# A change to a kernel

A Trainium2 kernel in raw Bass. Each change is traced through the code before it is run; then its result is given, and at the end why.

## The inputs

From the reference program:

~~~python
D_MODEL = 1024
BATCH = 1
SEQ = 128
DEPTH = 2
DEC_BATCH = 1
DEC_SEQ = 256
PAST_LEN = 128
GRID_W = 64
EPS = 1e-6
SSD_HEADS = 16
SSD_HEAD_DIM = 64
D_INNER = SSD_HEADS * SSD_HEAD_DIM
SSD_GROUPS = 2
HEADS_PER_GROUP = SSD_HEADS // SSD_GROUPS
SSD_STATE = 128
SSD_CONV = 3
SSD_CHUNK = 128
CONV_CH = D_INNER + 2 * SSD_GROUPS * SSD_STATE
MLA_HEADS = 16
Q_LORA = 384
KV_LORA = 256
QK_NOPE = 64
ROPE_DIM = 32
V_DIM = 64
ROPE_THETA = 10000.0
Q_BLOCK = 128
ATTN_SCALE = (QK_NOPE + ROPE_DIM) ** -0.5
FFT_GROUPS = 4
FFT_GROUP_W = 256
FFT_W = FFT_GROUPS * FFT_GROUP_W
D_FF = 2816
FFN_CONV = 3
N_BRANCH = 3
OFF_XBC = D_INNER
OFF_DT = OFF_XBC + CONV_CH
OFF_QD = OFF_DT + 2 * SSD_HEADS
OFF_KVD = OFF_QD + Q_LORA
OFF_FFT = OFF_KVD + KV_LORA + ROPE_DIM
IN_COLS = OFF_FFT + FFT_W
kernel_name = "hybrid_ssd_mla_fnet_diffusion_step"
~~~

The reference program's inputs, by name, type and shape:

~~~text
x_prompt: float32 [1, 128, 1024]
x_sample: float32 [1, 256, 1024]
cache_ckv: float32 [1, 2, 128, 256]
cache_kpe: float32 [1, 2, 128, 32]
state_ssm: float32 [1, 2, 2, 16, 64, 128]
c: float32 [1, 1024]
c_ctx: float32 [1024]
w_ada: float32 [2, 1024, 6144]
b_ada: float32 [2, 6144]
g_pre_mix: float32 [2, 1024]
g_post_mix: float32 [2, 1024]
g_pre_ffn: float32 [2, 1024]
g_post_ffn: float32 [2, 1024]
w_in: float32 [2, 1024, 4288]
w_gate: float32 [2, 1024, 3072]
b_gate: float32 [2, 3072]
w_o: float32 [2, 1024, 1024]
conv_ssd_w: float32 [2, 3, 1536]
conv_ssd_b: float32 [2, 1536]
dt_bias: float32 [2, 2, 16]
a_log: float32 [2, 2, 16]
d_skip: float32 [2, 16]
g_ssd_norm: float32 [2, 1024]
w_ssd_out: float32 [2, 1024, 1024]
g_q_norm: float32 [2, 384]
w_q_up: float32 [2, 384, 1536]
g_kv_norm: float32 [2, 256]
w_kv_up: float32 [2, 256, 2048]
w_mla_out: float32 [2, 1024, 1024]
w_fft_out: float32 [2, 1024, 1024]
w_up: float32 [2, 1024, 5632]
conv_ffn_w: float32 [2, 3, 5632]
conv_ffn_b: float32 [2, 5632]
w_down: float32 [2, 2816, 1024]
~~~

## The kernel

This version passes the check below. Parts that the changes do not touch are left out, as marked.

~~~python
from contextlib import ExitStack
import numpy as np
import concourse.bass as bass
from concourse import mybir
F32 = mybir.dt.float32
F32R = mybir.dt.float32r
BF16 = mybir.dt.bfloat16
ALU = mybir.AluOpType
ACT = mybir.ActivationFunctionType
AX = mybir.AxisListType
P = 128
LAYERS = 2
CTX, LAT, PAST = 128, 256, 128
T = CTX + LAT
KEYS = T + PAST
D = 1024
DB = D // P
# ... lines 18 to 29 left out
EPS = 1e-6
# ... lines 31 to 38 left out
for _name, _count in (("proj", 18), ("z", 8), ("out_ssd", 16), ("heads0", 8), ("heads1", 8),
                      ("out_mla", 16), ("f", 8), ("out_fft", 16), ("w_o", 8),
                      ("up0", 22), ("down0", 11), ("up1", 22), ("down1", 11)):
    STAGES[_name] = (TILES, _count)
    TILES += _count
TURNS = TILES // RING
assert TILES % RING == 0
SIDE = 12
SIDE_TILES = 4
SIDE_ARRIVED = [16, 16, 32, 32, 64, 64, 80, 80, 96, 96, 112, 112]
PARAMS = {}
N_PARAMS = 0
for _name, _count in (("b_ada", 48), ("g_pre_mix", 8), ("g_post_mix", 8), ("g_pre_ffn", 8), ("g_post_ffn", 8),
                      ("b_gate", 24), ("conv_w", 36), ("conv_b", 12), ("ffn_w", 132), ("ffn_b", 44),
                      ("d_skip", 8), ("g_ssd", 8), ("g_q", 3), ("g_kv", 2), ("dt_bias", 32), ("a_log", 32)):
    PARAMS[_name] = (N_PARAMS, _count)
# ... lines 55 to 61 stand in the diff
N_KEPT = CONSTS["dft_ch"][0]
N_DFT = N_CONSTS - N_KEPT
class Signal:
    def __init__(self, sem, per_layer):
        self.sem, self.per_layer = sem, per_layer
    def at(self, layer, n):
        return layer * self.per_layer + n
NORM_BLOCKS = (DB, KVB, QB, DB, DB, DB, DB)
DOWN_ORDER = (7, 0, 1, 2, 3, 4, 5, 6)
DVE_LINKS = 57
def build_program(nc, a_x, a_cond, a_state, a_ckv, a_kpe, a_params, a_consts, a_weights, a_ada,
                  o_x, o_ckv, o_kpe, o_state):
    ctx = ExitStack()
    with ctx:
        def sb(name, shape, dt=F32):
            return ctx.enter_context(nc.sbuf_tensor(name, shape, dt))
        def sem(name):
            return ctx.enter_context(nc.semaphore(name))
        def signal(name, per_layer):
            return Signal(sem(name), per_layer)
        consts = sb("consts", [P, N_KEPT])
        params = sb("params", [P, N_PARAMS])
        raw = sb("raw", [P, RING, 1024])
# ... lines 85 to 93 stand in the diff
        in_hi = sb("in_hi", [P, DB * T + KVB * KEYS + QB * T], F32R)
        in_lo = sb("in_lo", [P, DB * T + KVB * KEYS + QB * T], F32R)
        y_hi, y_lo = (v[:, 0:FF_H * T].rearrange("p (k n) -> p k n", k=FF_H) for v in (in_hi, in_lo))
        kvq_hi, kvq_lo = (v[:, DB * T:] for v in (in_hi, in_lo))
        wide = sb("wide", [P, DB, T])
        mix = sb("mix", [P, DB, T])
        root = sb("root", [P, T])
        rstd = sb("rstd", [P, T])
        conv = sb("conv", [P, AHEAD, T])
        gate = sb("gate", [P, T])
        gated = sb("gated", [P, T])
# ... lines 105 to 111 stand in the diff
            v = region[:, at:at + n]
            names = [chr(97 + i) for i in range(len(shape))]
            if len(shape) == 1:
                return v
            return v.rearrange(f"p ({' '.join(names)}) -> p {' '.join(names)}",
# ... lines 117 to 123 stand in the diff
        b_tok = view(4608, [CHUNKS, 256])
        cb = view(5376, [CHUNKS * 2, P])
        kpe_raw = region[:, 6144:6144 + CTX]
        xdt = view(6912, [2, D])
        decay = view(8960, [2 * HALF, P])
        h_state = view(8960, [2, D])
        x_end = view(6912, [2, D])
        off_tok = view(6912, [2, D])
        xs_tok = mix[:, :, :].rearrange(tok_major).rearrange("p (c n) -> p c n", c=CHUNKS)
        wide_tok = wide[:, :, :].rearrange(tok_major).rearrange("p (c n) -> p c n", c=CHUNKS)
        ctx_states = wide_tok
        scaled = wide_tok[:, 2, :]
        q_t = view(0, [HALF, T])
        k_t = view(3072, [HALF, KEYS])
        v_tok = view(7168, [4, HALF // 2, 3, HD])
        prob_t = view(10240, [2, PROB])
        rot = conv
        f_ch = view(0, [CHUNKS, GROUPS, 512])
        dft = view(12288 - N_DFT, [N_DFT])
        dts = sb("dts", [P, 9, CHUNKS * 32])
        dta_parts = sb("dta_parts", [P, 3, CHUNKS * 32], BF16)
        tri_bf = sb("tri_bf", [P, 2, P], BF16)
        far_bf = sb("far_bf", [P, 2, P], BF16)
        ident_bf = sb("ident_bf", [P, P], BF16)
        dt_t = gated[0:32, :]
# ... lines 149 to 154 stand in the diff
        def param(name, i=0, n=1):
            at = PARAMS[name][0]
            return params[:, at + i:at + i + n]
        ident = const("ident")
        ones = const("ones")
        tri = [const("tri")[:, 0:P], const("tri")[:, P:2 * P]]
        dft_ch = const("dft_ch").rearrange("p (k n) -> p k n", k=2)
# ... lines 162 to 167 stand in the diff
        q_lo = kvq_lo[:, KVB * KEYS:].rearrange("p (k n) -> p k n", k=QB)
        loaded = sem("loaded")
        stored = sem("stored")
        arrived = [Signal(sem(f"arrived{j}"), 16 * TURNS) for j in range(RING)]
        hi_made = signal("hi_made", TILES)
        lo_made = signal("lo_made", TILES)
        used = signal("used", TILES)
        taken = signal("taken", TILES)
        ready = sem("ready")
        cond_ready = sem("cond_ready")
        pool_marks, pe_marks, dve_marks = sem("pool_marks"), sem("pe_marks"), sem("dve_marks")
        squares = signal("squares", sum(NORM_BLOCKS))
        added = signal("added", 2 * (DB - 1))
        sums = signal("sums", 7)
        roots = signal("roots", 7)
# ... lines 183 to 189 stand in the diff
        h_value = signal("h_value", 2 * DB)
        h_latent = signal("h_latent", 2 * DB)
        h_hi_made = signal("h_hi_made", 2 * DB)
        h_lo_made = signal("h_lo_made", 2 * DB)
        kvq_value = signal("kvq_value", 5)
        kvq_hi_made = signal("kvq_hi_made", 5)
        kvq_lo_made = signal("kvq_lo_made", 5)
        y_value = signal("y_value", 2 * DB)
        y_hi_made = signal("y_hi_made", 4 * DB + FF_B)
        y_lo_made = signal("y_lo_made", 4 * DB + FF_B)
        conv_mid = signal("conv_mid", XBC_B + 2 * FF_B)
        conv_left = signal("conv_left", XBC_B + 2 * FF_B)
        conv_done = signal("conv_done", XBC_B + 2 * FF_B)
# ... lines 203 to 279 left out
        def anew(eng, L):
            number = eng.alloc_register()
            eng.reg_mov(number, L)
            return eng.snap(number, min_val=0, max_val=LAYERS - 1)
# ... lines 284 to 296 left out
        def dt_turn(pe, L):
            pe.wait_ge(misc_copied.sem, misc_copied.at(L, 1))
            settle(pe, pe_marks)
            for c in range(CHUNKS):
                m = pe.transpose(ps[:, 6, c * 32:(c + 1) * 32], dt_t[:, c * P:(c + 1) * P], ident[0:32, 0:32])
            m.then_inc(dt_turned.sem, 1)
        def cumulate(pe, L):
            pe.wait_ge(dt_ready.sem, dt_ready.at(L, 1))
            dta = dts[:, 1, :].rearrange("p (c d h) -> p c d h", c=CHUNKS, d=2)
            for d in range(2):
                pe.matmul(acum_ps[:, d * 48:(d + 1) * 48], tri[d], dta[:, :, d, :], start=True, stop=True)
            pe.matmul(acum_ps[:, 96:192], ones, dts[:, 1, :], start=True, stop=True).then_inc(acum_sums.sem, 1)
        TOKEN_ORDER = [(2, 0), (0, 3), (1, 0)]
        def ssd(pe, L):
            for n, (c, at) in enumerate(TOKEN_ORDER):
# ... lines 312 to 315 left out
                if n == 1:
                    pe.wait_ge(rows_out.sem, rows_out.at(L, 5))
                cols = slice(c * P, (c + 1) * P)
                for b in range(10):
                    m = pe.transpose(flat[:, at + b * P:at + (b + 1) * P], xbc[:, b, cols], ident)
# ... lines 321 to 371 left out
            for c in range(2):
                for b in range(DB):
                    m = pe.transpose(ps[:, 2 * c + b // 4, b % 4 * P:(b % 4 + 1) * P], off_tok[:, c, b * P:(b + 1) * P],
                                     ident)
# ... lines 376 to 391 left out
        def attention(pe, L, half, product, weights, tile_in):
            t0 = STAGES[f"heads{half}"][0]
            for i in range(4):
# ... lines 395 to 398 left out
                for hh in range(2):
                    m = product(ps[:, 2 * (t % AHEAD) + hh, 0:T],
                                [(*weights(t, hh * QB + kk), q_hi[:, kk, :], q_lo[:, kk, :]) for kk in range(QB)])
                m.then_inc(used.sem, 1)
            for i in range(2):
                t = t0 + 4 + i
                tile_in(L, t)
                for b in range(2):
                    m = product(ps[:, 2 * (t % AHEAD) + b, :],
                                [(*weights(t, b * KVB + kk), ckv_hi[:, kk, :], ckv_lo[:, kk, :]) for kk in range(KVB)])
                m.then_inc(used.sem, 1)
            for i in range(2):
                t = t0 + 6 + i
                tile_in(L, t)
                for s in range(KEYS // P):
                    cols = slice(s * P, (s + 1) * P)
                    parts = []
                    for kk in range(KVB):
                        wh, wl = weights(t, 0, n=256, at=kk * 256)
                        parts.append((ckv_hi[:, kk, cols], ckv_lo[:, kk, cols], wh, wl))
# ... lines 419 to 433 left out
            def maxima(h):
                pe.wait_ge(maxed.sem, maxed.at(L, base + h + 1))
                for qt in range(CHUNKS):
                    m = pe.matmul(ps[96:97, 6, qt * P:(qt + 1) * P], stat[:, 3 * (h % 2) + qt:3 * (h % 2) + qt + 1], ident,
# ... lines 438 to 472 left out
        def fourier(pe, L):
            pe.wait_ge(f_ready.sem, f_ready.at(L, DB))
            pe.wait_ge(dft_in.sem, dft_in.at(L, 16))
            for i in range(CHUNKS * GROUPS):
# ... lines 477 to 479 left out
                for kk in range(2):
                    m = pe.matmul(ps[:, 4 + i % 4, :], wide[:, 2 * g + kk, c * P:(c + 1) * P], dft_ch[:, kk, :],
                                  start=(kk == 0), stop=(kk == 1))
# ... lines 483 to 561 left out
        def ssd_act(L, act):
            def token_major(n):
# ... lines 564 to 566 left out
                act.activation(xs_tok[:, c, :], flat[:, at:at + 1024], ACT.Copy)
                act.activation(b_tok[:, c, :], flat[:, at + 1024:at + 1280], ACT.Copy).then_inc(tok_ready.sem, 1)
            token_major(0)
            act.wait_ge(kvq_value.sem, kvq_value.at(L, 5))
            for k in range(QB):
                act.activation(q_hi[:, k, :], low[:, KVB + k, :], ACT.Copy).then_inc(kvq_hi_made.sem, 1)
# ... lines 573 to 579 left out
            for n in range(2):
                act.wait_ge(states_made.sem, states_made.at(L, n + 1))
                act.activation(ctx_states[:, n, :], flat[:, n * 1024:(n + 1) * 1024], ACT.Copy)\
# ... lines 583 to 595 left out
        def attention_act(L, act, refill, half):
            t0 = STAGES[f"heads{half}"][0]
            for i in range(4):
                t = t0 + i
                refill(L, t, t // RING, t % RING)
                act.activation(q_t[0:64, 2 * i:2 * i + 2, :], ps[0:64, 2 * (t % 2):2 * (t % 2) + 2, 0:T], ACT.Copy)\
                   .then_inc(q_plain.sem, 1)
            for i in range(2):
                t = t0 + 4 + i
                refill(L, t, t // RING, t % RING)
                act.activation(k_t[0:64, 4 * i:4 * i + 4:2, :], ps[0:64, 2 * (t % 2):2 * (t % 2) + 2, :], ACT.Copy)\
                   .then_inc(k_even.sem, 1)
            for i in range(2):
# ... lines 609 to 611 left out
                for s in range(4):
                    m = act.activation(v_tok[:, s, 2 * i:2 * i + 2, 0:3:2, :],
                                       flat[:, b * 512 + s * 256:b * 512 + (s + 1) * 256]
                                       .rearrange("p (h e n) -> p h e n", h=2, e=2), ACT.Copy)
# ... lines 616 to 620 left out
            def max_row(h):
                act.wait_ge(max_turned.sem, max_turned.at(L, base + h + 1))
                act.activation(q_t[96:97, h, :], ps[96:97, 6, 0:T], ACT.Copy, scale=-1.0).then_inc(max_in.sem, 1)
# ... lines 624 to 637 left out
        def o_hi(L, b):
            nc.scalar.wait_ge(o_ready.sem, o_ready.at(L, 2 * b + 2))
            nc.scalar.activation(y_hi[:, b, :], wide[:, b, :], ACT.Copy).then_inc(y_hi_made.sem, 1)
# ... lines 641 to 788 left out
        def attention_dve(L, dve, link, split, tick_taken, half):
            t0 = STAGES[f"heads{half}"][0]
            for i in range(4):
# ... lines 792 to 798 left out
                dve.tensor_tensor(rot[64:96, :, :], ps[96:128, b:b + 2, 0:T], repeat(rope[96:128, :], 2), ALU.mult)\
                   .then_inc(q_rot.sem, 1)
                dve.tensor_tensor(q_t[64:96, 2 * i:2 * i + 2, :], ps[64:96, b:b + 2, 0:T], repeat(rope[64:96, :], 2),
# ... lines 802 to 820 left out
            def maxima(h):
                dve.wait_ge(scored.sem, scored.at(L, base + h + 1))
                at = 3 * (h % 2)
                dve.tensor_reduce(stat[:, at:at + 1], ps[:, 0, 0:CTX], AX.X, ALU.max)
                dve.tensor_reduce(stat[:, at + 1:at + 3], flat[:, CTX:CTX + 2 * T].rearrange("p (i n) -> p i n", i=2),
# ... lines 826 to 852 left out
        def _(sp):
            total = LAYERS * TILES
# ... lines 855 to 865 left out
        def _(pool):
            pool.dma_start(cond[:, :, :], a_cond).then_inc(loaded, 16)
            pool.dma_start(consts[:, :], a_consts[:, 0:N_KEPT]).then_inc(loaded, 16)
            pool.dma_start(x[:, :, :], a_x).then_inc(loaded, 16)
            def side_load(L, g):
# ... lines 871 to 880 left out
                if g in (4, 5):
                    pool.dma_start(side_three[g], a_ada[L, g, :, 0:3072]).then_inc(into, 16)
                    pool.dma_start(side_last, a_ada[L, g, :, 3072:4096]).then_inc(into, 16)
                else:
                    pool.dma_start(side_slot[g % 2], a_ada[L, g].rearrange("p (i n) -> p i n", i=SIDE_TILES))\
                        .then_inc(into, 16)
            with pool.Fori(0, LAYERS) as L:
# ... lines 888 to 929 left out
                for g in range(6, SIDE):
                    side_load(L, g)
            pool.wait_ge(x_ready.sem, x_ready.at(LAYERS, DB))
            pool.dma_start(o_x, x[:, :, :]).then_inc(stored, 16)
            pool.wait_ge(stored, 16 * (2 * LAYERS + 1))
            pool.wait_ge(state_out.sem, LAYERS * 32)
            for j in range(AHEAD):
                pool.wait_ge(arrived[j].sem, 16 * (LAYERS * TURNS + 1))
        @block.tensor
        def _(pe):
# ... lines 940 to 952 left out
            def tile_product(t, j, hi, lo, parts=None, banks=2):
                for kk in range(DB):
                    if parts:
                        pe.wait_ge(parts[0].sem, parts[1] + kk)
                    m = product(ps[:, tile_bank(j, banks), 0:T], [(*weights(j, kk), hi[:, kk, :], lo[:, kk, :])],
                                first=(kk == 0), last=(kk == DB - 1))
# ... lines 959 to 967 left out
            def added_sum(L, which):
                pe.wait_ge(added.sem, added.at(L, (which + 1) * (DB - 1)))
                pe.matmul(ps[:, 7, 0:T], ones, mix[:, 0, :], start=True, stop=True).then_inc(sums.sem, 1)
            def norm_sum(L, n, sq, order=None):
                blocks = NORM_BLOCKS[n - 1]
                order = order or range(blocks)
                for i in range(blocks):
                    pe.wait_ge(squares.sem, squares_at(L, n, i + 1))
                    m = pe.matmul(ps[:, 7, 0:T], ones, sq[:, order[i], :], start=(i == 0), stop=(i == blocks - 1))
                    if i == blocks - 1:
                        m.then_inc(sums.sem, 1)
            def out_project(L, stage, branch):
                def body(t, turn, j, k):
                    tile_in(L, t)
                    first = isinstance(k, int) and k == 1
                    tile_product(t, j, *((h_hi, h_lo) if j % 2 == 0 else (y_hi, y_lo)),
# ... lines 984 to 1009 stand in the diff
            pe.wait_ge(side_used.sem, 2)
            with pe.Fori(0, LAYERS) as L:
                side(L, 0)
# ... lines 1013 to 1021 stand in the diff
                side(L, 4)
                norm_sum(L, 3, mix[:, KVB + QB:, :])
# ... lines 1024 to 1032 stand in the diff
                out_project(L, "out_mla", 1)
                project(L, "f", h_hi, h_lo)
                fourier(pe, L)
# ... lines 1036 to 1053 stand in the diff
                        pe.wait_ge(cols_taken.sem, cols_taken.at(L, 5))
                    pe.wait_ge(taken.sem, taken.at(L, STAGES[f"down{half}"][0] + AHEAD))
                    def down(t, turn, j, k, half=half):
                        pe.wait_ge(lo_made.sem, lo_made.at(L, t + 1))
                        pe.wait_ge(y_lo_made.sem, y_lo_made.at(L, 4 * DB + half * FF_H + 1 + k))
                        for b in range(DB):
                            wh, wl = weights(j, b)
                            m = product(ps[:, b, 0:T], [(wh, wl, y_hi[:, k, :], y_lo[:, k, :])],
                                        first=(k == 0), last=(k == FF_H - 1))
                        m.then_inc(used.sem, 1)
                    t0 = STAGES[f"down{half}"][0]
                    for k in range(FF_H):
                        down(t0 + k, (t0 + k) // RING, (t0 + k) % RING, k)
# ... lines 1067 to 1073 stand in the diff
                act.wait_ge(used.sem, used.at(L, t + 1))
                nxt = (j + AHEAD) % RING
                act.wait_ge(arrived[nxt].sem, arrived[nxt].at(L, 16 * (turn + (j + AHEAD) // RING + 1)))
# ... lines 1077 to 1085 stand in the diff
                act.wait_ge(sums.sem, sums.at(L, n))
                act.activation(root[:, :], ps[:, 7, 0:T], ACT.Sqrt, scale=1.0 / width, bias=eps[:, 0:1])\
                   .then_inc(roots.sem, 1)
            def modulate(L, which):
                def hi(k):
                    n = which * DB + k + 1
                    act.wait_ge(h_value.sem, h_value.at(L, n))
                    act.wait_ge(h_latent.sem, h_latent.at(L, n))
                    act.activation(h_hi[:, k, :], wide[:, k, :], ACT.Copy).then_inc(h_hi_made.sem, 1)
                for k in range(DB):
                    act.wait_ge(scaled_by.sem, scaled_by.at(L, 2 * which * DB + k + 1))
                    if k == 0:
                        act.wait_ge(cols_used.sem, cols_used.at(L, which + 1))
                    act.activation(wide[:, k, CTX:T], wide[:, k, CTX:T], ACT.Identity,
                                   scale=coef[:, 3 * which, k, 1:2], bias=coef[:, 3 * which + 1, k, 1:2])\
                       .then_inc(h_latent.sem, 1)
# ... lines 1102 to 1111 stand in the diff
            with act.Fori(0, LAYERS) as L:
                for k in range(DB):
# ... lines 1114 to 1121 stand in the diff
                modulate(L, 0)
                def centre(L, j, w_name, b_name, k):
                    act.activation(conv[:, j % 2, :], ps[:, tile_bank(j, 4), 0:T], ACT.Identity,
                                   scale=param_at(w_name, k, 3, 1), bias=param_at(b_name, k, 1, 0))\
                       .then_inc(conv_mid.sem, 1)
                def xbc_silu(j, k):
                    act.wait_ge(conv_done.sem, conv_done.at(L, k + 1))
                    act.activation(xbc[:, k, :], conv[:, j % 2, :], ACT.Silu).then_inc(silu_done.sem, 1)
                def proj(t, turn, j, k):
                    refill(L, t, turn, j)
                    if not (isinstance(k, int) and k < 2):
                        act.wait_ge(silu_done.sem, silu_done.at(L, k - 1))
                    centre(L, j, "conv_w", "conv_b", k)
# ... lines 1135 to 1138 left out
                for k in range(XBC_B, 18):
                    t = t0 + k
                    refill(L, t, t // RING, t % RING)
                    if k == XBC_B:
                        xbc_silu(k - 1, k - 1)
                        bank = ps[:, tile_bank(t, 4), :]
                        act.activation(dt_t[:, :], bank[0:32, 0:T], ACT.Copy)
                        act.activation(kpe_raw[64:96, :], bank[64:96, 0:CTX], ACT.Copy).then_inc(misc_copied.sem, 1)
# ... lines 1147 to 1150 left out
                act.activation(dts[:, 0, :], ps[:, 6, 0:96], ACT.Copy).then_inc(dt_in.sem, 1)
                norm(L, 2, KVL)
# ... lines 1153 to 1157 left out
                for k in range(KVB):
                    act.activation(ckv_hi[:, k, :], ckv[:, k, :], ACT.Copy).then_inc(kvq_hi_made.sem, 1)
# ... lines 1160 to 1162 left out
                norm(L, 3, QL)
                ssd_act(L, act)
                def z_tile(t, turn, j, k):
                    refill(L, t, turn, j)
                    act.activation(conv[:, j % 2, :], ps[:, 2 * (j % 2), 0:T], ACT.Silu).then_inc(silu_done.sem, 1)
# ... lines 1168 to 1174 left out
                norm(L, 4, D)
                for k in range(DB):
                    act.wait_ge(y_value.sem, y_value.at(L, DB + k + 1))
                    act.activation(y_hi[:, k, :], wide[:, k, :], ACT.Copy).then_inc(y_hi_made.sem, 1)
# ... lines 1179 to 1184 left out
                def f_tile(t, turn, j, k):
                    refill(L, t, turn, j)
                    act.activation(wide[:, k, :], ps[:, 2 * (j % 2), 0:T], ACT.Copy).then_inc(f_ready.sem, 1)
                through(act, "f", f_tile)
                for i in range(CHUNKS * GROUPS):
                    act.wait_ge(ch_made.sem, ch_made.at(L, i + 1))
                    act.activation(f_ch[:, i // GROUPS, i % GROUPS, :], ps[:, 4 + i % 4, :], ACT.Copy)\
                       .then_inc(ch_taken.sem, 1)
                for b in range(DB):
                    act.wait_ge(pos_made.sem, pos_made.at(L, b + 1))
                    act.activation(y_hi[:, b, :], ps[:, 4 + b % 4, 0:T], ACT.Copy).then_inc(y_hi_made.sem, 1)
                gates(L, act, refill, "out_fft", 2)
                for k in range(DB):
# ... lines 1198 to 1200 left out
                    act.activation(y_hi[:, k, :], mix[:, k, :], ACT.Copy).then_inc(y_hi_made.sem, 1)
                rows(L, 6)
                def wo_tile(t, turn, j, k):
# ... lines 1204 to 1207 left out
                    act.activation(wide[:, k, :], ps[:, 2 * (j % 2), 0:T], ACT.Copy).then_inc(wo_ready.sem, 1)
                through(act, "w_o", wo_tile)
                L = anew(act, L)
                norm(L, 5, D)
# ... lines 1212 to 1216 left out
                norm(L, 6, D)
                rows(L, 9)
                modulate(L, 1)
                for half in range(2):
                    base = half * FF_B
                    def finish(j, k, a, i, half=half, base=base):
                        if a:
                            act.wait_ge(conv_done.sem, conv_done.at(L, k + (XBC_B + base + 1)))
                            act.activation(gate[:, :], conv[:, j % 2, :], ACT.Silu).then_inc(silu_done.sem, 1)
                        else:
                            act.wait_ge(ag_value.sem, ag_value.at(L, i + (half * FF_H + 1)))
                            act.activation(y_hi[:, i, :], gated[:, :], ACT.Copy).then_inc(y_hi_made.sem, 1)
# ... lines 1229 to 1244 left out
                    if half == 0:
                        act.wait_ge(down_made.sem, down_made.at(L, 1))
                        act.activation(wide[:, 4:8, :], ps[:, 4:8, 0:T], ACT.Copy).then_inc(down_taken_act.sem, 1)
# ... lines 1248 to 1250 left out
                norm(L, 7, D)
        @block.vector
        def _(dve):
# ... lines 1254 to 1266 left out
            def norm(L, n):
                dve.wait_ge(roots.sem, roots.at(L, n))
                link(L, dve.reciprocal(rstd[:, :], root[:, :]))
            def times_rstd(n, k, src):
                dve.tensor_tensor(wide[:, k, :], src[:, k, :], rstd[:, :], ALU.mult).then_inc(scaled_by.sem, 1)
            def modulate(L, which):
                def lo(k):
                    dve.wait_ge(h_hi_made.sem, h_hi_made.at(L, which * DB + k + 1))
                    lo_part(h_lo[:, k, :], wide[:, k, :], h_hi[:, k, :]).then_inc(h_lo_made.sem, 1)
                for k in range(DB):
                    dve.wait_ge(scaled_by.sem, scaled_by.at(L, 2 * which * DB + k + 1))
                    dve.tensor_scalar(wide[:, k, 0:CTX], wide[:, k, 0:CTX], coef[:, 3 * which, k, 0:1],
                                      coef[:, 3 * which + 1, k, 0:1], ALU.mult, ALU.add).then_inc(h_value.sem, 1)
                    if k >= 2:
                        lo(k - 2)
                lo(DB - 2)
# ... lines 1283 to 1292 stand in the diff
                if kind == 1:
                    link(L, dve.scalar_tensor_tensor(
                        out=out, in0=mod[:, :, :], scalar=1.0,
                        in1=spread(param(("g_pre_mix", "g_pre_ffn")[which], 0, DB), 2), op0=ALU.add, op1=ALU.mult))
                elif kind == 2:
                    link(L, dve.tensor_tensor(out, mod[:, :, :],
                                              spread(param(("g_post_mix", "g_post_ffn")[which], 0, DB), 2), ALU.mult))
            def add_squares(L, which, k):
                dve.wait_ge(squares.sem, squares_at(L, 4 + which, k + 1))
                if k > 1:
                    dve.wait_ge(added.sem, added.at(L, which * (DB - 1) + k - 1))
                dve.tensor_tensor(mix[:, 0, :], mix[:, 0, :], mix[:, k, :], ALU.add).then_inc(added.sem, 1)
            def residual(L, which, signal_):
# ... lines 1306 to 1319 left out
                    m = dve.scalar_tensor_tensor(out=buf[:, lo + 1:hi], in0=bank[:, lo:hi - 1],
                                                 scalar=param_at(w_name, k, 3, 0), in1=buf[:, lo + 1:hi],
                                                 op0=ALU.mult, op1=ALU.add)
                m.then_inc(conv_left.sem, 1)
                dve.wait_ge(conv_left.sem, conv_left.at(L, n + 1))
                for lo, hi in SEGS:
                    m = dve.scalar_tensor_tensor(out=buf[:, lo:hi - 1], in0=bank[:, lo + 1:hi],
                                                 scalar=param_at(w_name, k, 3, 2), in1=buf[:, lo:hi - 1],
                                                 op0=ALU.mult, op1=ALU.add)
                m.then_inc(conv_done.sem, 1)
                dve.wait_ge(conv_done.sem, conv_done.at(L, n + 1))
                tick_taken()
            for _ in range(2):
# ... lines 1333 to 1341 stand in the diff
            dve.tensor_copy(ident_bf[:, :], ident)
            for t in range(AHEAD):
                dve.wait_ge(hi_made.sem, t + 1)
                dve.tensor_tensor(w_lo[:, t, :], raw[:, t, :], w_hi[:, t, :].bitcast(F32), ALU.subtract)\
                   .then_inc(lo_made.sem, 1)
            for _ in range(AHEAD):
                tick_taken()
            for _ in range(DB):
                after(dve).then_inc(x_ready.sem, 1)
            with dve.Fori(0, LAYERS) as L:
# ... lines 1352 to 1360 stand in the diff
                def conv_tile(t, turn, j, k):
                    split(L, t, turn, j)
                    taps(L, k, j, "conv_w", k, None)
                t0 = STAGES["proj"][0]
                sub_stage(dve, t0, XBC_B, conv_tile)
                t = t0 + XBC_B
                j = t % RING
                split(L, t, t // RING, j)
                dve.wait_ge(misc_copied.sem, misc_copied.at(L, 1))
                bank = ps[:, tile_bank(j, 4), :]
                dve.tensor_tensor(gated[64:96, :], bank[32:64, 0:T], rope[32:64, :], ALU.mult).then_inc(kpe_ready.sem, 1)
                dve.tensor_tensor(kpe[64:96, 0:T], bank[64:96, 0:T], rope[64:96, :], ALU.mult).then_inc(kpe_ready.sem, 1)
                dve.wait_ge(kpe_ready.sem, kpe_ready.at(L, 2))
# ... lines 1374 to 1382 left out
                norm(L, 2)
# ... lines 1384 to 1393 left out
                norm(L, 3)
# ... lines 1395 to 1411 left out
                norm(L, 4)
# ... lines 1413 to 1434 left out
                norm(L, 5)
# ... lines 1436 to 1438 left out
                norm(L, 6)
# ... lines 1440 to 1476 left out
                norm(L, 7)
# ... lines 1478 to 1482 left out
def dft(n, scale):
    i = np.arange(n)
    angle = 2 * np.pi * ((i[:, None] * i[None, :]) % n) / n
    return np.cos(angle) * scale, np.sin(angle) * scale
def rope_swap():
    q = ROPE // 4
    i = np.arange(ROPE)
    second = (i // q) % 2 == 1
    return np.where(second, i - q, i + q), np.where(second, 1.0, -1.0)
def constant_tables():
    out = np.zeros((P, N_CONSTS), np.float32)
    def put(name, value):
        at, n = CONSTS[name]
        out[:, at:at + n] = np.asarray(value, np.float64).reshape(P, n)
    i = np.arange(P)
# ... lines 1498 to 1503 stand in the diff
    put("dft_lat", np.stack([c, -s], 1).reshape(2, P, 2, LAT).transpose(1, 0, 2, 3))
    c, s = dft(CTX, CTX ** -0.5)
    put("dft_ctx", np.stack([c, -s], 1))
    quarter = ROPE // 4
    inv = (10000.0 ** (-np.arange(quarter, dtype=np.float32) / quarter)).astype(np.float32)
    t = np.arange(LAT)
    pos = np.stack([t // 64, t % 64]).astype(np.float32)
    f = np.arange(ROPE)
    angle = (pos[f // (2 * quarter)] * inv[f % quarter][:, None]).astype(np.float32).astype(np.float64)
    _, sign = rope_swap()
    table = np.zeros((P, T))
    cos = np.concatenate([np.ones((ROPE, CTX)), np.cos(angle)], 1)
    sin = np.concatenate([np.zeros((ROPE, CTX)), np.sin(angle) * sign[:, None]], 1)
    table[32:64], table[64:96], table[96:128] = sin, cos, sin
    put("rope", table)
    return out
def pack_weights(w):
    tiles = np.zeros((LAYERS * TILES, P, 1024), np.float32)
# ... lines 1522 to 1524 left out
    for layer in range(LAYERS):
        w_in, w_gate, w_up = w["w_in"][layer], w["w_gate"][layer], w["w_up"][layer]
        def put(stage, k, m):
            tile = tiles[layer * TILES + STAGES[stage][0] + k]
            m = m.transpose(1, 0, 2).reshape(P, -1)
            tile[:, :m.shape[1]] = m
        def cols(matrix, at, n=P):
            return matrix[:, at:at + n].reshape(-1, P, n)
        for k in range(XBC_B):
            put("proj", k, cols(w_in, o_xbc + k * P))
        pe = w_in[:, o_kv + KVL:o_kv + KVL + ROPE]
        put("proj", XBC_B, np.concatenate([w_in[:, o_dt:o_dt + 32], pe[:, swap], pe, pe], 1).reshape(-1, P, P))
        for k in range(KVB):
            put("proj", XBC_B + 1 + k, cols(w_in, o_kv + k * P))
        for k in range(QB):
            put("proj", XBC_B + 1 + KVB + k, cols(w_in, o_q + k * P))
        for k in range(DB):
            put("z", k, cols(w_in, k * P))
            put("f", k, cols(w_in, o_f + k * P))
            put("w_o", k, cols(w["w_o"][layer], k * P))
            for b, name in enumerate(("ssd", "mla", "fft")):
                put(f"out_{name}", 2 * k, cols(w_gate, b * D + k * P))
                put(f"out_{name}", 2 * k + 1, cols(w[f"w_{name}_out"][layer], k * P))
        q_up = w["w_q_up"][layer].reshape(QB, P, HEADS, HD + ROPE)
        q_up = np.concatenate([q_up, q_up[..., HD:][..., swap]], 3)
        kv_up = w["w_kv_up"][layer].reshape(KVB, P, HEADS, 2 * HD)
        for half in range(2):
            for i in range(4):
                h = half * HALF + 2 * i
                put(f"heads{half}", i, q_up[:, :, h:h + 2].transpose(2, 0, 1, 3).reshape(2 * QB, P, P))
            for i in range(2):
                h = half * HALF + 4 * i
                k_part = kv_up[:, :, h:h + 4, :HD].reshape(KVB, P, 2, 2 * HD).transpose(2, 0, 1, 3)
                put(f"heads{half}", 4 + i, k_part.reshape(2 * KVB, P, P))
                put(f"heads{half}", 6 + i, kv_up[:, :, h:h + 4, HD:].reshape(KVB, P, 4 * HD))
            for i in range(FF_H):
                b = half * FF_H + i
                put(f"up{half}", 2 * i, cols(w_up, b * P))
                put(f"up{half}", 2 * i + 1, cols(w_up, (FF_B + b) * P))
# ... lines 1564 to 1571 stand in the diff
        at, n = PARAMS[name]
        out[:, :, at:at + n] = value.transpose(1, 0, 2)
    def columns(v):
        return v.reshape(LAYERS, -1, P).transpose(2, 0, 1)
    for name in ("b_ada", "g_pre_mix", "g_post_mix", "g_pre_ffn", "g_post_ffn", "b_gate"):
        put(name, columns(w[name]))
    put("g_ssd", columns(w["g_ssd_norm"]))
    put("g_q", columns(w["g_q_norm"]))
    put("g_kv", columns(w["g_kv_norm"]))
    put("conv_b", columns(w["conv_ssd_b"]))
    put("conv_w", w["conv_ssd_w"].reshape(LAYERS, 3, XBC_B, P).transpose(3, 0, 2, 1).reshape(P, LAYERS, -1))
    put("ffn_b", w["conv_ffn_b"].reshape(LAYERS, 2, FF_B, P).transpose(3, 0, 2, 1).reshape(P, LAYERS, -1))
    put("ffn_w", w["conv_ffn_w"].reshape(LAYERS, 3, 2, FF_B, P).transpose(4, 0, 3, 2, 1).reshape(P, LAYERS, -1))
    put("d_skip", columns(np.repeat(w["d_skip"], HD, axis=1)))
    put("dt_bias", np.broadcast_to(w["dt_bias"].reshape(1, LAYERS, 32), (P, LAYERS, 32)))
    put("a_log", np.broadcast_to(w["a_log"].reshape(1, LAYERS, 32), (P, LAYERS, 32)))
    return out
def feature_major(v):
    return v.reshape(v.shape[0], -1, P).transpose(2, 1, 0)
def kernel(**inputs):
    import concourse.bacc as bacc
    from concourse.bass_utils import run_bass_kernel_spmd
    w = {k: np.ascontiguousarray(v) for k, v in inputs.items()}
    arrays = {
        "in_x": feature_major(np.concatenate([w["x_prompt"][0], w["x_sample"][0]], 0)),
        "in_cond": feature_major(np.stack([w["c_ctx"], w["c"][0]])),
        "in_state": w["state_ssm"][0].transpose(0, 4, 1, 2, 3).reshape(LAYERS, STATE, 2, D),
        "in_ckv": w["cache_ckv"][0].reshape(LAYERS, PAST, KVB, P).transpose(0, 3, 2, 1),
# ... lines 1600 to 1605 left out
    arrays = {k: np.ascontiguousarray(v) for k, v in arrays.items()}
    outs = {
        "out_x": (P, DB, T),
        "out_ckv": (LAYERS, P, KVB, CTX),
        "out_kpe": (LAYERS, ROPE, CTX),
        "out_state": (LAYERS, 2, STATE, D),
# ... lines 1612 to 1617 left out
    y = r["out_x"].transpose(2, 1, 0).reshape(T, D)
    return (
        y[None, :CTX], y[None, CTX:],
        r["out_ckv"].transpose(0, 3, 2, 1).reshape(1, LAYERS, CTX, KVL),
        r["out_kpe"].transpose(0, 2, 1)[None],
        r["out_state"].reshape(LAYERS, 2, STATE, HEADS, HD).transpose(0, 1, 3, 4, 2)[None],
    )
~~~

## The check

Each version is built for the chip and then run in the instruction-level simulator with its race detector on. The run must end, and the outputs must be finite and agree with the reference within bounds. A version can fail by a data race, a semaphore race, a deadlock, NaN or inf, wrong values, a read of memory that it has not written, or a refusal by the build. The simulator fills memory that was never written with NaN and refuses most reads of bytes that still belong to an earlier tile.

## Change 1, to the kernel above

~~~diff
--- before.py
+++ after.py
@@ -55,7 +55,7 @@
     N_PARAMS += _count
 CONSTS = {}
 N_CONSTS = 0
-for _name, _count in (("ident", 128), ("tri", 256), ("ones", 128), ("rope", T), ("dft_ch", 2 * 512),
+for _name, _count in (("ident", 128), ("tri", 256), ("ones", 128), ("rope", T), ("pick", 4), ("dft_ch", 2 * 512),
                       ("dft_lat", 2 * 2 * 256), ("dft_ctx", 2 * 128)):
     CONSTS[_name] = (N_CONSTS, _count)
     N_CONSTS += _count
@@ -85,9 +85,9 @@
         w_hi = sb("w_hi", [P, AHEAD, 1024], F32R)
         w_lo = sb("w_lo", [P, AHEAD, 1024], F32R)
         x = sb("x", [P, DB, T])
-        cond = sb("cond", [P, DB, 2])
-        cond_pad = sb("cond_pad", [P, DB, 14])
+        cond_pad = sb("cond_pad", [P, DB, 32])
         mod = sb("mod", [P, DB, 2])
+        cond = mod
         coef = sb("coef", [P, 6, DB, 2])
         h_hi = sb("h_hi", [P, DB, T], F32R)
         h_lo = sb("h_lo", [P, DB, T], F32R)
@@ -105,7 +105,7 @@
         kpe = sb("kpe", [96, KEYS])
         low = mix[:, 0:KVB + QB, :]
         ckv = sb("ckv", [P, KVB, KEYS])
-        stat = sb("stat", [P, 64])
+        stat = sb("stat", [P, 8])
         region = sb("region", [P, 12 * 1024])
         def view(at, shape):
             n = int(np.prod(shape))
@@ -117,7 +117,7 @@
                                **dict(zip(names[1:], shape[1:])))
         tok_major = "p k n -> p (k n)"
         side_slot = [view(0, [SIDE_TILES, 1024]), view(4096, [SIDE_TILES, 1024])]
-        mod_rows = region[0:8, 12032:12032 + 2 * P].rearrange("p (i n) -> p i n", i=2)
+        mod_rows = region[:, 12032:12032 + 2 * P]
         side_three = {4: wide[:, :, :].rearrange(tok_major), 5: view(0, [3 * 1024])}
         side_last = view(11008, [1024])
         xbc = view(0, [XBC_B, T])
@@ -149,6 +149,7 @@
         ps = ctx.enter_context(nc.psum_tensor("ps", [P, 8, 512], F32))
         flat = ps[:, :, :].rearrange("p b n -> p (b n)")
         acum_ps = ps[:, 6, 96:96 + 192]
+        mod_cols = ps[:, 4, T:T + 16]
         def const(name):
             at, n = CONSTS[name]
             return consts[:, at:at + n] if at < N_KEPT else dft[:, at - N_KEPT:at - N_KEPT + n]
@@ -162,6 +163,7 @@
         dft_lat = const("dft_lat").rearrange("p (k s n) -> p k s n", k=2, s=2)
         dft_ctx = const("dft_ctx").rearrange("p (s n) -> p s n", s=2)
         rope = const("rope")
+        pick = const("pick")
         ckv_hi = kvq_hi[:, 0:KVB * KEYS].rearrange("p (k n) -> p k n", k=KVB)
         ckv_lo = kvq_lo[:, 0:KVB * KEYS].rearrange("p (k n) -> p k n", k=KVB)
         q_hi = kvq_hi[:, KVB * KEYS:].rearrange("p (k n) -> p k n", k=QB)
@@ -183,7 +185,7 @@
         side_in = [Signal(sem(f"side_in{i}"), 112) for i in range(2)]
         side_used = signal("side_used", SIDE)
         rows_out = signal("rows_out", SIDE)
-        cols_made = signal("cols_made", SIDE // 2)
+        cols_made = signal("cols_made", SIDE)
         cols_taken = signal("cols_taken", SIDE // 2)
         cols_used = signal("cols_used", 2)
         scaled_by = signal("scaled_by", 4 * DB)
@@ -984,26 +986,25 @@
                                  (y_lo_made, y_lo_made.at(L, branch * DB + 1)) if first else None)
                 assert STAGES[stage][0] % 2 == 0
                 through(pe, stage, body)
-            def side(L, g, between=None):
+            def side(L, g):
                 pe.wait_ge(side_in[g % 2].sem, side_in[g % 2].at(L, SIDE_ARRIVED[g]))
-                for i in range(SIDE_TILES):
-                    if g in (4, 5):
-                        tile = side_three[g][:, i * 1024:(i + 1) * 1024] if i < 3 else side_last
-                    else:
-                        tile = side_slot[g % 2][:, i, :]
-                    for kk in range(DB):
-                        m = pe.matmul(ps[0:8, 5 + g % 2, 0:P], cond_pad[:, kk, 6 - 2 * i:14 - 2 * i],
-                                      tile[:, kk * P:(kk + 1) * P], start=(i == 0 and kk == 0),
-                                      stop=(i == SIDE_TILES - 1 and kk == DB - 1))
-                    if between and i == 1:
-                        between()
+                for kk in range(DB // 2):
+                    for i in range(SIDE_TILES):
+                        if g in (4, 5):
+                            tile = side_three[g][:, i * 1024:(i + 1) * 1024] if i < 3 else side_last
+                        else:
+                            tile = side_slot[g % 2][:, i, :]
+                        m = pe.matmul(ps[32 * i:32 * i + 32, 5 + g % 2, 0:256], cond_pad[:, i % 2 * (DB // 2) + kk, :],
+                                      tile[:, kk * 256:(kk + 1) * 256], start=(kk == 0), stop=(kk == DB // 2 - 1))
                 m.then_inc(side_used.sem, 1)
-            def columns(L, v):
-                pe.wait_ge(rows_out.sem, rows_out.at(L, 2 * v + 2))
-                if v:
+            def columns(L, g):
+                v = g // 2
+                pe.wait_ge(rows_out.sem, rows_out.at(L, g + 1))
+                if v and g % 2 == 0:
                     pe.wait_ge(cols_taken.sem, cols_taken.at(L, v))
                 for p in range(2):
-                    m = pe.matmul(ps[:, 4, 8 * p:8 * p + 8], mod_rows[:, p, :], ident[0:8, 0:8], start=True, stop=True)
+                    m = pe.matmul(mod_cols[:, 8 * (g % 2) + 4 * p:8 * (g % 2) + 4 * p + 4], mod_rows[:, p * P:(p + 1) * P],
+                                  pick, start=True, stop=True)
                 m.then_inc(cols_made.sem, 1)
             pe.wait_ge(loaded, 48)
             pe.wait_ge(cond_ready, 2)
@@ -1013,9 +1014,11 @@
                 side(L, 1)
                 norm_sum(L, 1, wide)
                 columns(L, 0)
+                columns(L, 1)
                 side(L, 2)
                 side(L, 3)
-                columns(L, 1)
+                columns(L, 2)
+                columns(L, 3)
                 project(L, "proj", h_hi, h_lo, (h_lo_made, h_lo_made.at(L, 1)), banks=4)
                 dt_turn(pe, L)
                 norm_sum(L, 2, mix[:, KVB + QB:, :])
@@ -1024,9 +1027,11 @@
                 ssd(pe, L)
                 pe.wait_ge(y_added.sem, y_added.at(L, 2 * CHUNKS - 1))
                 project(L, "z", h_hi, h_lo)
-                side(L, 5, lambda: added_sum(L, 0))
+                columns(L, 4)
+                side(L, 5)
+                added_sum(L, 0)
                 out_project(L, "out_ssd", 0)
-                columns(L, 2)
+                columns(L, 5)
                 pe.wait_ge(cols_taken.sem, cols_taken.at(L, 3))
                 attention(pe, L, 0, product, weights, tile_in)
                 attention(pe, L, 1, product, weights, tile_in)
@@ -1036,18 +1041,23 @@
                 out_project(L, "out_fft", 2)
                 side(L, 6)
                 project(L, "w_o", y_hi, y_lo, (y_lo_made, y_lo_made.at(L, 3 * DB + 1)))
-                side(L, 7, lambda: added_sum(L, 1))
-                columns(L, 3)
+                columns(L, 6)
+                side(L, 7)
+                added_sum(L, 1)
+                columns(L, 7)
                 side(L, 8)
                 norm_sum(L, 6, mix)
+                columns(L, 8)
                 side(L, 9)
-                columns(L, 4)
+                columns(L, 9)
                 for half in range(2):
                     if half:
                         pe.wait_ge(down_taken.sem, down_taken.at(L, 1))
                         pe.wait_ge(down_taken_act.sem, down_taken_act.at(L, 1))
                     project(L, f"up{half}", h_hi, h_lo, None if half else (h_lo_made, h_lo_made.at(L, DB + 1)),
                             banks=4)
+                    if half:
+                        columns(L, 10)
                     side(L, 10 + half)
                     pe.wait_ge(rows_out.sem, rows_out.at(L, 11 + half))
                     if half == 0:
@@ -1067,7 +1077,7 @@
                     m = pe.matmul(ps[0:1, 7, 510:511], ones[:, 0:1], ones[:, 0:1], start=True, stop=True)
                     m.then_inc(down_made.sem, 1)
                 norm_sum(L, 7, mix, DOWN_ORDER)
-                columns(L, 5)
+                columns(L, 11)
         @block.scalar
         def _(act):
             def refill(L, t, turn, j):
@@ -1077,9 +1087,9 @@
                 act.activation(w_hi[:, j % AHEAD, :], raw[:, nxt, :], ACT.Copy).then_inc(hi_made.sem, 1)
             def rows(L, g):
                 act.wait_ge(side_used.sem, side_used.at(L, g + 3))
-                if g >= 2:
-                    act.wait_ge(cols_made.sem, cols_made.at(L, g // 2))
-                act.activation(mod_rows[:, g % 2, :], ps[0:8, 5 + g % 2, 0:P], ACT.Copy).then_inc(rows_out.sem, 1)
+                if g:
+                    act.wait_ge(cols_made.sem, cols_made.at(L, g))
+                act.activation(mod_rows[:, :], ps[:, 5 + g % 2, 0:2 * P], ACT.Copy).then_inc(rows_out.sem, 1)
             def square(sq, src):
                 act.activation(sq, src, ACT.Square).then_inc(squares.sem, 1)
             def norm(L, n, width):
@@ -1102,10 +1112,10 @@
                     if k:
                         hi(k - 1)
                 hi(DB - 1)
-            eps = stat[:, 63:64]
+            eps = stat[:, 7:8]
             act.wait_ge(loaded, 48)
             act.wait_ge(ready, 1)
-            act.activation(cond_pad[:, :, 6:8], cond[:, :, :], ACT.Silu).then_inc(cond_ready, 1)
+            act.activation(cond_pad[:, :, 0:2], cond[:, :, :], ACT.Silu).then_inc(cond_ready, 1)
             for t in range(AHEAD):
                 act.wait_ge(arrived[t].sem, 16)
                 act.activation(w_hi[:, t, :], raw[:, t, :], ACT.Copy).then_inc(hi_made.sem, 1)
@@ -1114,8 +1124,8 @@
                     act.wait_ge(x_ready.sem, x_ready.at(L, k + 1))
                     square(wide[:, k, :], x[:, k, :])
                 rows(L, 0)
+                norm(L, 1, D)
                 rows(L, 1)
-                norm(L, 1, D)
                 rows(L, 2)
                 rows(L, 3)
                 act.wait_ge(params_in.sem, params_in.at(L, 16))
@@ -1283,10 +1293,10 @@
                 lo(DB - 1)
             def vector(L, v):
                 which, kind = v // 3, v % 3
-                dve.wait_ge(cols_made.sem, cols_made.at(L, v + 1))
+                dve.wait_ge(cols_made.sem, cols_made.at(L, 2 * v + 2))
                 out = coef[:, 3 * which + (1, 0, 2)[kind], :, :]
                 m = dve.tensor_tensor(out if kind == 0 else mod[:, :, :],
-                                      ps[:, 4, 0:16].rearrange("p (k s) -> p k s", s=2),
+                                      mod_cols.rearrange("p (k s) -> p k s", s=2),
                                       spread(param("b_ada", v * DB, DB), 2), ALU.add)
                 m.then_inc(cols_taken.sem, 1)
                 dve.wait_ge(cols_taken.sem, cols_taken.at(L, v + 1))
@@ -1333,9 +1343,8 @@
                 after(dve).then_inc(side_used.sem, 1)
             after(dve).then_inc(caches_free.sem, 1)
             dve.wait_ge(loaded, 48)
-            dve.memset(cond_pad[:, :, 0:6], 0.0)
-            dve.memset(cond_pad[:, :, 8:14], 0.0).then_inc(cond_ready, 1)
-            dve.memset(stat[:, 63:64], EPS).then_inc(ready, 1)
+            dve.memset(cond_pad[:, :, 2:32], 0.0).then_inc(cond_ready, 1)
+            dve.memset(stat[:, 7:8], EPS).then_inc(ready, 1)
             for d in range(2):
                 dve.tensor_copy(tri_bf[:, d, :], tri[d])
                 dve.tensor_scalar(far_bf[:, d, :], tri[d], 1.0, 1e30, ALU.subtract, ALU.mult)
@@ -1352,9 +1361,9 @@
                 dve.wait_ge(params_in.sem, params_in.at(L, 16))
                 settle(dve, dve_marks)
                 norm(L, 1)
+                vector(L, 0)
                 for k in range(DB):
                     times_rstd(L, k, x)
-                vector(L, 0)
                 vector(L, 1)
                 after(dve).then_inc(cols_used.sem, 1)
                 modulate(L, 0)
@@ -1498,6 +1507,7 @@
     put("ident", np.eye(P))
     put("tri", np.concatenate([i[:, None] <= i[None, :], i[:, None] >= i[None, :]], 1))
     put("ones", np.ones((P, P)))
+    put("pick", (i[:, None] // 64 == np.arange(4)[None, :] // 2) & (i[:, None] % 32 == np.arange(4)[None, :] % 2))
     c, s = dft(GROUP_W, GROUP_W ** -0.5)
     put("dft_ch", np.concatenate([c, s], 1).reshape(2, P, 512).transpose(1, 0, 2))
     c, s = dft(LAT, LAT ** -0.5)
@@ -1564,8 +1574,8 @@
                 put(f"down{half}", i, w["w_down"][layer][b * P:(b + 1) * P].reshape(1, P, D))
     return tiles
 def pack_ada(w):
-    m = w["w_ada"].reshape(LAYERS, DB, P, SIDE, SIDE_TILES, P)
-    return m.transpose(0, 3, 2, 4, 1, 5).reshape(LAYERS, SIDE, P, SIDE_TILES * 1024)
+    m = w["w_ada"].reshape(LAYERS, 2, DB // 2, P, SIDE, 2, 2, P)
+    return m.transpose(0, 4, 3, 6, 1, 2, 5, 7).reshape(LAYERS, SIDE, P, SIDE_TILES * 1024)
 def pack_params(w):
     out = np.zeros((LAYERS, P, N_PARAMS), np.float32)
     def put(name, value):
~~~

### Trace

1. The diff in order.
- CONSTS gains `pick` (4 columns) before `dft_ch`.
- `cond_pad` becomes [P, 8, 32]; `cond` becomes an alias of `mod`; `stat` goes from 64 to 8 columns.
- `mod_rows` becomes one slot on all 128 partitions, region columns 12032..12288.
- `mod_cols` is bank 4, columns 384..400. `cols_made` counts 12 per layer.
- `side` writes four 32-partition groups of bank 5 or 6, 256 columns; `between` is gone. `columns` runs per g.
- PE schedule: `columns` 0..11 placed one by one. ACT: `rows` copies [128, 256], waits for `cols_made` g; `norm(L, 1, D)` moves ahead of `rows(L, 1)`. `eps` is column 7.
- DVE: `vector` waits for 2v+2; one memset of `cond_pad`; `vector(L, 0)` moves ahead of `times_rstd`.
- Host: `pick` table, new `pack_ada` order.

2. Constants. ident 128 + tri 256 + ones 128 + rope 384 = 896, so `pick` is 896..900 and N_KEPT = 900. `const` takes `consts` when at < N_KEPT, and 896 passes. N_DFT stays 1024+1024+256 = 2304, so `dft` still starts at 9984. The load `a_consts[:, 0:N_KEPT]` brings `pick` in, and PE has `wait_ge(loaded, 48)`.

3. Values. `pack_ada` splits rows into (half, kk, p) and columns into (g, a, b, n), then orders them L, g, p, b, half, kk, a, n. Tile i is therefore b = i//2, half = i%2, and inside it kk*256 + a*128 + n. The stationary operand `cond_pad[:, i % 2 * (DB // 2) + kk, :]` is K block 4*half+kk, which matches. Group i leaves on partition 32i+s the half-sum of column g*512 + a*256 + b*128 + n.
`pick` column j = 2b+s is one where p//64 == b and p%32 == s, that is partitions 64b+s and 64b+32+s: the two halves. Output column 8(g%2)+4a+2b+s is 2k+s with k = 4(g%2)+2a+b, the block wanted. For g=11, a=1, b=1, s=1 it gives 15, k=7. Correct.

4. Are all operands written and finite? Partitions 32i+2..32i+31 come from `cond_pad` columns 2..31, memset to 0.0. `rows` copies 128 by 256, all written by i=0..3. No NaN can meet a zero of `pick`.

5. Accumulation. Four groups are open together in one bank, each with start at kk=0. The Trainium skill's PSUM page says a first matmul clears bits over the bank times the quadrants it writes, and that groups in different quadrants are independent. Each group is exactly one quadrant at 0/32/64/96, 32 wide, a legal column tile. Different column tiles may access the same bank together. The increment rides on the last matmul, and matmuls complete in program order. Closed.

6. `cond_ready`: the ACT Silu adds 1 and the single memset adds 1; PE waits for 2. They write disjoint columns. Could `mod` be overwritten while ACT reads `cond`? The first `mod` write is in `vector(L, 1)`, after `cols_made`, which follows PE's `wait_ge(cond_ready, 2)`, which needs the Silu. Ordered.

7. Layer start, counts. PE: side 0, side 1, norm_sum 1, columns 0 (rows_out 1), columns 1 (rows_out 2). ACT: rows 0, norm 1, rows 1 (cols_made 1), rows 2 (cols_made 2, side 2). DVE: norm 1, vector 0 (cols_made 2). PE side 2 rewrites bank 5 after rows_out 2, so rows 0 has read it. Columns 2 waits for rows_out 3 and cols_taken 1, given by vector 0, which needs neither `times_rstd` nor later PE work. Columns 3 needs rows 3, which needs cols_made 3 from columns 2. No cycle.

8. `rows(L, 0)` has no `cols_made` wait: can it overwrite `mod_rows` while columns 11 of the previous layer reads it? It waits for `side_used.at(L, 3)`, 15 in layer 1, given by side 0 of that layer, which follows columns 11 on PE. Matmuls complete in order, so the read is over.

9. Middle. Rows 4 needs cols_made 4, issued before `proj`. Columns 4 stands after `z`, with cols_taken 2 long met. Then side 5, added_sum, out_ssd, columns 5, and `cols_taken.at(L, 3)` before attention. Rows 5 needs cols_made 5 and side 5, both ahead of anything that waits for it. `added_sum` after side 5 rather than inside it only delays norm 4; side 5 does not wait for norm 4. The ACT place of rows 4 and 5 is left out, but for rows 5 either order against norm 4 ends.
Between columns 4 and 5 bank 4 columns 384..392 must survive: side 5 is in bank 6 and the sum in bank 7. The `tile_bank` formula is left out, but tile products write only 0:T, below 384.

10. Does the wider `mod_rows` strike another view? `side_last` ends at 12032, `decay` and `h_state` at 11008, `xbc` at 4608. `dft` covers 12032..12288, and `prob_t` may reach there (PROB is left out). Attention starts after cols_taken 3, so after columns 5. The `dft` load also overlaps `v_tok` (7168..10240), so it must come after attention. Rows 6 writes after ACT has taken the Fourier results, when PE has finished with `dft`. The same column range was already used on partitions 0..8 over the same life, so the wider extent meets full-height neighbours only.

11. Later half. Columns 6 (rows_out 7, cols_taken 3), side 7, added_sum, columns 7 (rows_out 8). Norm 5 on ACT needs only added_sum; rows 7 needs side 7 and cols_made 7 from columns 6. Side 8 reuses bank 5 after rows 6. Columns 8 needs rows 8 and cols_taken 4, from vector 3, which waits for cols_made 8. If vector 3 stands behind DVE norm 6, that needs norm_sum 6, issued before columns 8. Rows 9 then needs cols_made 9 and side 9. No cycle.

12. FFN. Columns 10 runs after up1, when half 0's readers of bank 4 have been waited for by `down_taken` and `down_taken_act`, and `cols_taken.at(L, 5)` was met in half 0. Its result must survive down1, which starts a group in bank 4. That writes `ps[:, b, 0:T]`, columns 0..383; start clears bits, not data. Columns 384..392 stay until columns 11 fills 392..400 and vector 5 waits for 12. Columns 11 starts after norm_sum 7, whose squares follow the readings of the down results. Rows 11 needs cols_made 11 = columns 10, before side 11.

13. Wider side writes, quadrants 1..3 of banks 5 and 6. Side g follows a `columns` that waited for rows g-2: side 4 after columns 3, side 5 after columns 4, side 11 after columns 10. The ssd transposes at the second chunk wait for `rows_out.at(L, 5)`. The one-quadrant reads `ps[96:97, 6]` lie inside attention, between side 5 and side 6. Before down, rows_out 11+half is waited for.

14. DVE order. `vector(L, 0)` is kind 0 and has no `link`, so DVE_LINKS = 57 holds. `times_rstd` still follows the linked reciprocal.

15. Space per partition, with RING taken as 4 (its line is left out). consts 3600, params 1652, raw 16384, w 16384, x 12288, cond_pad 1024, mod 64, coef 384, h 24576, in 41984, wide and mix 24576, root to gated 9216, kpe 2048, ckv 4096, stat 32, region 49152, dts 3456, bf16 tables 1856. Total 212772 against about 212,800 (about 208 KiB): a few tens of bytes left, tight but inside. Growth is 304 bytes.

16. `stat`: printed uses reach column 5 (3*(h%2)+2), with eps at 7. Left-out attention lines could use more; no printed line does.

17. Weighing. No fault follows from the printed lines. The riskiest new access is the half result in bank 4 kept across down1, closed by `ps[:, b, 0:T]` with `mod_cols = ps[:, 4, T:T + 16]`. What remains is the thin space margin and the left-out uses of `stat`. The forecast is a pass.

Verdict before the run: it passes the check (chance of passing: 84 in 100).

### Result

The version passed the check. It also gave the right result on a Trainium2 chip.

## Why change 1 passed

A near version failed with a data race:

~~~text
PsumBankConflict: PSUM bank conflict (core 0): DVE READ(ps) and the earlier PE WRITE(ps) both use PSUM bank 4, partitions 0-31, and nothing orders them: the earlier instruction is PE instruction #78 and engine DVE is only synchronized with PE instructions through #60.
Prior Instruction I-505 :  PE Matmult out=[dt.float32@ps_set+2452:[[4096, 128], [1, 4]]] in=[dt.float32@consts_set+896:[[900, 128], [1, 4]], dt.float32@region_set+12160:[[12288, 128], [1, 128]]] start_tensor_calc=True stop_tensor_calc=True tile_size=(128, 128) tile_position=(0, 0)  update:S[cols_made]++1
[cut]
~~~

From that version to this one (the hunks that bear on the fault; 3 others are left out):

~~~diff
--- before.py
+++ after.py
@@ -150,6 +150,5 @@
         flat = ps[:, :, :].rearrange("p b n -> p (b n)")
         acum_ps = ps[:, 6, 96:96 + 192]
-        def mod_cols(v):
-            return ps[:, 4, T + 16 * (v % 2):T + 16 * (v % 2) + 16]
+        mod_cols = ps[:, 4, T:T + 16]
         def const(name):
             at, n = CONSTS[name]
@@ -1002,8 +1001,8 @@
                 v = g // 2
                 pe.wait_ge(rows_out.sem, rows_out.at(L, g + 1))
-                if v >= 2:
-                    pe.wait_ge(cols_taken.sem, cols_taken.at(L, v - 1))
+                if v and g % 2 == 0:
+                    pe.wait_ge(cols_taken.sem, cols_taken.at(L, v))
                 for p in range(2):
-                    m = pe.matmul(mod_cols(v)[:, 8 * (g % 2) + 4 * p:8 * (g % 2) + 4 * p + 4], mod_rows[:, p * P:(p + 1) * P],
+                    m = pe.matmul(mod_cols[:, 8 * (g % 2) + 4 * p:8 * (g % 2) + 4 * p + 4], mod_rows[:, p * P:(p + 1) * P],
                                   pick, start=True, stop=True)
                 m.then_inc(cols_made.sem, 1)
@@ -1014,8 +1013,8 @@
                 side(L, 0)
                 side(L, 1)
+                norm_sum(L, 1, wide)
                 columns(L, 0)
-                norm_sum(L, 1, wide)
+                columns(L, 1)
                 side(L, 2)
-                columns(L, 1)
                 side(L, 3)
                 columns(L, 2)
@@ -1298,5 +1297,5 @@
                 out = coef[:, 3 * which + (1, 0, 2)[kind], :, :]
                 m = dve.tensor_tensor(out if kind == 0 else mod[:, :, :],
-                                      mod_cols(v).rearrange("p (k s) -> p k s", s=2),
+                                      mod_cols.rearrange("p (k s) -> p k s", s=2),
                                       spread(param("b_ada", v * DB, DB), 2), ALU.add)
                 m.then_inc(cols_taken.sem, 1)
~~~

The weak spot is bank 4, where PE writes the modulation columns and DVE reads them in `vector`. The Trainium skill's PSUM page says two engines may not touch one bank and quadrant at once, even at disjoint columns.

The near version gave alternate vectors different columns and waited only `if v >= 2`. Its message names output offset 2452 = 2048 + 404: bank 4, column 384 + 16 + 4, so odd v, even g, p = 1. Counting PE matmuls gives 16 + 16 + 2 + 8 + 16 + 2 = 60 through `columns(L, 1)`, then 16 + 2 = 78. So #78 is the second matmul of `columns(L, 2)`. The DVE read is likely `vector(L, 0)`, which waits only for `cols_made` 2, that is #60.

Here `if v and g % 2 == 0` with `cols_taken.at(L, v)` makes `columns(L, 2)` wait for that read. Odd g needs no wait of its own: `vector` v starts only at `cols_made` 2v+2.

`columns(L, 0)` still has no such wait. In the second layer, `norm_sum(L, 1, wide)` ahead of it waits for squares of the new `x`, which likely follow `vector` 5; the residual's lines are left out. The run that passed covered both layers with the race detector on and reported nothing there.

The trace in hindsight. The forecast was right. Step 7 decided it, by tying columns 2 to cols_taken 1. But steps 7 and 8 checked the layer boundary only for `mod_rows`; `columns(L, 0)` against the previous `vector` 5 in bank 4 was never tested. The bank rule between DVE reads and PE writes was not stated either, though step 12 did see the earlier readers of bank 4 waited for before columns 10. Steps 9 and 12 argued by columns, which keeps data but not the bank rule. Steps 9, 10, 11, 15 and 16 leaned on left-out lines. The pass settles the space doubt of step 15 (212772 bytes on RING = 4) and the `stat` doubt of step 16.

To carry over. When small PE results move within a PSUM bank that DVE reads, check for each write that a wait covers the last DVE read of the whole bank, disjoint columns included, and check the first write of the next loop trip too.
